# A change to a kernel

A Trainium2 kernel in Tile. Each change is traced through the code before it is run; then its result is given, and at the end why.

## The inputs

From the reference program:

~~~python
D_MODEL = 1024
BATCH = 1
SEQ = 1024
DEPTH = 2
GRID_W = 64
ROPE_THETA = 10000.0
Q_BLOCK = 128
RMS_EPS = 1e-6
LN_EPS = 1e-5
HEAD_DIM = 64
GQA_Q_HEADS = 8
GQA_KV_HEADS = 2
GQA_GROUP = GQA_Q_HEADS // GQA_KV_HEADS
GQA_WIDTH = GQA_Q_HEADS * HEAD_DIM
HY_WIDTH = 256
HY_EMB = 33
HY_FILTER_HIDDEN = 64
HY_FAST_DECAY = 0.3
HY_SLOW_DECAY = 1.5
HY_TARGET = 1e-2
MLA_HEADS = 4
MLA_Q_RANK = 256
MLA_KV_RANK = 128
MLA_NOPE = 64
MLA_ROPE = 32
MLA_V = 64
MLA_WIDTH = MLA_HEADS * MLA_V
D_MIX = GQA_WIDTH + HY_WIDTH + MLA_WIDTH
IN_SIZES = (GQA_WIDTH, GQA_KV_HEADS * HEAD_DIM, GQA_KV_HEADS * HEAD_DIM,
            3 * HY_WIDTH, MLA_Q_RANK, MLA_KV_RANK, MLA_ROPE)
D_IN = sum(IN_SIZES)
IN_SPLITS = tuple(int(s) for s in np.cumsum(IN_SIZES)[:-1])
N_MEM = 256
MEM_HEADS = 4
MEM_HEAD_DIM = D_MODEL // MEM_HEADS
N_EXPERTS = 16
EC_FACTOR = 2
EXPERT_FF = 512
DN_ALPHA = (2 * DEPTH) ** 0.25
DN_BETA = (8 * DEPTH) ** -0.25
~~~

The reference program's inputs, by name, type and shape:

~~~text
x: float32 [1, 1024, 1024]
mem: float32 [1, 256, 1024]
w_in: float32 [2, 1024, 1952]
gqa_q_norm: float32 [2, 64]
gqa_k_norm: float32 [2, 64]
hy_conv_w: float32 [2, 3, 768]
hy_conv_b: float32 [2, 768]
hy_w1: float32 [2, 33, 64]
hy_b1: float32 [2, 64]
hy_w2: float32 [2, 64, 64]
hy_b2: float32 [2, 64]
hy_w3: float32 [2, 64, 64]
hy_b3: float32 [2, 64]
hy_wout: float32 [2, 64, 512]
hy_freq: float32 [2, 64]
hy_decay: float32 [2, 2, 256]
hy_bias: float32 [2, 256]
mla_q_norm: float32 [2, 256]
mla_w_uq: float32 [2, 256, 384]
mla_kv_norm: float32 [2, 128]
mla_w_ukv: float32 [2, 128, 512]
w_o: float32 [2, 1024, 1024]
ln1_g: float32 [2, 1024]
ln1_b: float32 [2, 1024]
xa_wq: float32 [2, 1024, 1024]
xa_wkv: float32 [2, 1024, 2048]
xa_wo: float32 [2, 1024, 1024]
ln2_g: float32 [2, 1024]
ln2_b: float32 [2, 1024]
moe_router: float32 [2, 1024, 16]
moe_w_gate: float32 [2, 16, 1024, 512]
moe_w_up: float32 [2, 16, 1024, 512]
moe_w_down: float32 [2, 16, 512, 1024]
ln3_g: float32 [2, 1024]
ln3_b: float32 [2, 1024]
~~~

## The kernel

This version passes the check below. Parts that the changes do not touch are left out, as marked.

~~~python
import math
from contextlib import ExitStack
import numpy as np
import concourse.bacc as bacc
import concourse.bass as bass
import concourse.tile as tile
from concourse import mybir
from concourse.bass_utils import run_bass_kernel_spmd
F32 = mybir.dt.float32
F32R = mybir.dt.float32r
BF16 = mybir.dt.bfloat16
U32 = mybir.dt.uint32
AF = mybir.ActivationFunctionType
OP = mybir.AluOpType
AX = mybir.AxisListType
D = 1024
N = 1024
DEPTH = 2
NT = 8
NE = 16
CAP = 128
ALPHA = (2 * DEPTH) ** 0.25
C_COLS = 416
MLA_SCALE = 96 ** -0.5
XA_SCALE = 256 ** -0.5
NA = 41
MANUAL = {mybir.EngineType.PE, mybir.EngineType.Activation, mybir.EngineType.DVE}
SPLIT = lambda e: 3 if e < 8 else 4
TAIL = 88
ML0 = 1
FM = 14
HY0 = 3
AT0 = 14
UC = 1
UG = 3
EM = 8
TK = lambda t: (9, 10, 0, 6)
BG = lambda t, i: t < 7 or i < 9
BGL = (4, 2, 5, 0)
LS = lambda per, t: False
SPP = lambda j: "p" if j == 3 else "v"
BATCH = ((0, 4), (4, 2))
LASTN = 2
TL = lambda t: "v"
LN3 = (6, 4, 4, 3)
DEEP = lambda e: 37
GP = lambda u, i: "p" if i and u == 1 else "v"
DP = lambda u, i: "p" if i and u else "v"
CHP = 0
TP = 0
MV1 = 1
PJ = (14, 15, 16, 17, 18)
GB = (88, 93)
MEMX = {94: 2, 95: 3, 96: 3}
WL = (0, 0, 2, 2)
PLC = (14, 2)
RS = 94
QW = 1
QT0 = 1
VS3 = 1
PS = 97
WG = {9: 2, 10: 2}
R4 = 4
ST = lambda nc: nc.scalar
YB = 1
EARLY = {4: 1, 5: 2, 6: 2, 7: 6, 8: 5}
def rope_tables(dim):
    row = np.repeat(np.arange(N // 64), 64).astype(np.float32)
    col = np.tile(np.arange(64), N // 64).astype(np.float32)
    r = dim // 2
    inv = (np.float32(10000.0) ** (-(np.arange(r // 2, dtype=np.float32) * np.float32(2.0) / np.float32(r)))).astype(np.float32)
    c, s = [], []
    for pos in (row, col):
        ang = (pos[:, None] * inv[None, :]).astype(np.float32).astype(np.float64)
        c += [np.cos(ang), np.cos(ang)]
        s += [-np.sin(ang), np.sin(ang)]
    return np.concatenate(c, 1).astype(np.float32), np.concatenate(s, 1).astype(np.float32)
def shape_constants():
# ... lines 79 to 92 left out
    out["k_tri"] = np.stack([(i[:, None] <= i[None, :]), np.ones((128, 128), bool)]).astype(np.float32)
    out["k_iota"] = np.arange(1, CAP + 1, dtype=np.float32)
    out["k_tok"] = np.stack(np.meshgrid(np.arange(8), i, indexing="ij"), -1).astype(np.float32)
    m, k = np.arange(256), np.arange(256)
# ... lines 97 to 108 left out
    return out
class Weight:
    def __init__(self, net, view, shape, name, le="v"):
        self.net, self.shape, self.name, self.le, self.parts = net, shape, name, le, None
        self.raw = net.big(shape, name=name)
        net.nc.sync.dma_start(self.raw, view)
    def get(self):
        if self.parts is None:
            h = self.net.big(self.shape, F32R, name=self.name + "h")
            lo = self.net.big(self.shape, F32R, name=self.name + "l")
            self.net.split(h, lo, self.raw, self.le)
            self.parts = h, lo
        return self.parts
class Net:
    def __init__(self, ctx, tc, A, taps=None):
        self.tc, self.nc, self.A, self.taps = tc, tc.nc, A, taps
        self.cp = ctx.enter_context(tc.tile_pool(name="cp", bufs=1))
        self.ap = ctx.enter_context(tc.tile_pool(name="ap", bufs=NA))
        self.tp = ctx.enter_context(tc.tile_pool(name="tp", bufs=6))
        self.sp = ctx.enter_context(tc.tile_pool(name="sp", bufs=4))
        self.ps = ctx.enter_context(tc.tile_pool(name="ps", bufs=2, space=bass.MemoryType.PSUM))
        self.dp = ctx.enter_context(tc.tile_pool(name="dp", bufs=1, space=bass.MemoryType.DRAM))
        self.flip = 0
    def big(self, shape=(128, 1024), dt=F32, name="a"):
        return self.ap.tile(list(shape), dt, tag="A", name=name)
    def tmp(self, shape=(128, 512), dt=F32, name="t"):
        return self.tp.tile(list(shape), dt, tag="t", name=name)
    def sml(self, n=8, tag="s", dt=F32):
        return self.sp.tile([128, n], dt, tag=tag, name=tag)
    def psS(self, shape=(128, 1024)):
        return self.ps.tile(list(shape), F32, tag="S", name="S")
    def psT(self, shape=(128, 512)):
        return self.ps.tile(list(shape), F32, tag="T", name="T", bufs=2)
    def psO(self, shape=(128, 512)):
        return self.ps.tile(list(shape), F32, tag="O", name="O", bufs=2)
    def tap(self, name, ap):
        if self.taps and name in self.taps:
            self.nc.sync.dma_start(self.taps[name], ap)
    def split(self, h, l, src, le="v"):
        self.nc.scalar.activation(h, src, AF.Copy)
        (self.nc.vector if le == "v" else self.nc.gpsimd).tensor_sub(l, src, h.bitcast(F32))
    def evac(self, dst, src):
        self.flip ^= 1
        if self.flip:
            self.nc.vector.tensor_copy(dst, src)
        else:
            self.nc.scalar.activation(dst, src, AF.Copy)
    def mm3(self, out, ah, al, bh, bl, start, stop):
        mm = self.nc.tensor.matmul
        mm(out, ah, bh, start=start, stop=False)
        mm(out, ah, bl, start=False, stop=False)
        mm(out, al, bh, start=False, stop=stop)
    def bcast(self, row, n, name):
        t = self.big((128, n), name=name) if n > 512 else self.cp.tile([128, n], F32, name=name, tag=name)
        self.nc.sync.dma_start(t, bass.AP(tensor=row.tensor, offset=row.offset, ap=[[0, 128], [1, n]]))
        return t
    def consts(self):
        nc, cp, A = self.nc, self.cp, self.A
        self.ident = cp.tile([128, 128], F32, name="ident")
        nc.sync.dma_start(self.ident, A["k_ident"])
        self.eps = cp.tile([128, 2], F32, name="eps")
        nc.vector.memset(self.eps[:, 0:1], 1e-6)
        nc.vector.memset(self.eps[:, 1:2], 1e-5)
        self.x1d = [self.dp.tile([N, D], F32, name=f"x1d{l}") for l in range(DEPTH)]
        self.x2d = [self.dp.tile([N, D], F32, name=f"x2d{l}") for l in range(DEPTH)]
        self.yd = [self.dp.tile([N, D], F32, name=f"yd{l}") for l in range(DEPTH)]
        self.x3d = self.dp.tile([N, D], F32, name="x3d")
        self.cd = [self.dp.tile([N, C_COLS], F32, name=f"cd{l}") for l in range(DEPTH)]
        self.kvd = [self.dp.tile([8, 128, 1024], F32, name=f"kvd{l}") for l in range(DEPTH)]
        self.ld = [self.dp.tile([20, 128, 1024], F32, name=f"ld{l}") for l in range(DEPTH)]
        self.zd = [self.dp.tile([4, 128, 1024], F32, name=f"zd{l}") for l in range(DEPTH)]
        self.fd = [self.dp.tile([4, 128, 1024], F32, name=f"fd{l}") for l in range(DEPTH)]
    def tables(self):
        nc, cp, A = self.nc, self.cp, self.A
        self.rope32 = cp.tile([128, 8, 2, 32], F32, name="rope32")
        nc.sync.dma_start(self.rope32, A["k_rope32"].rearrange("(t p) c d -> p t c d", p=128))
        tri = self.tmp((128, 2, 128), name="tri")
        nc.sync.dma_start(tri, A["k_tri"].rearrange("j p m -> p j m"))
        self.tri = cp.tile([128, 2, 128], BF16, name="trib")
        nc.vector.tensor_copy(self.tri, tri)
        self.iota = cp.tile([128, CAP], F32, name="iota")
        nc.sync.dma_start(self.iota, bass.AP(tensor=A["k_iota"].tensor, offset=A["k_iota"].offset, ap=[[0, 128], [1, CAP]]))
        self.aff = cp.tile([128, 8, 32], F32, name="aff")
        nc.vector.memset(self.aff, 0.0)
        self.payload = cp.tile([128, 8, 16, 5], BF16, name="payload")
        tok = cp.tile([128, 8, 2], F32, name="tok")
        nc.sync.dma_start(tok, A["k_tok"].rearrange("t p j -> p t j"))
        nc.vector.tensor_copy(self.payload[:, :, :, 0:2], tok.unsqueeze(2).to_broadcast([128, 8, 16, 2]))
    def new_T(self):
        return [[None] * 4, [None] * 4], [[None] * 4, [None] * 4]
    def to_T(self, T, pair, xs):
        H, L = T
# ... lines 201 to 214 left out
    def tok(T, t, k):
        return T[t // 4][k // 2][:, k % 2, (t % 4) * 128:(t % 4) * 128 + 128]
    @staticmethod
    def half(T, hf, k):
        return T[hf][k // 2][:, k % 2, :]
    def rms_rope(self, P, nt, nh, cs, up="p"):
        nc = self.nc
        P4 = P.rearrange("p t (h d) -> p t h d", d=64)
        sh = [128, nt, nh, 64]
        sq = self.tmp(sh, name="sq")
        nc.scalar.activation(sq, P4, AF.Square)
        ss = self.sml(8, "ss")
# ... lines 227 to 230 left out
        nc.vector.reciprocal(ri, sd)
        xn = self.tmp(sh, name="xn")
        nc.vector.tensor_tensor(xn, P4, ri.rearrange("p (t h) -> p t h", t=nt).unsqueeze(3).to_broadcast(sh), OP.mult)
        t1 = self.tp.tile(sh, F32, tag="m", name="xr", bufs=3)
        (nc.vector if up == "v" else nc.gpsimd).tensor_tensor(t1, xn, cs[:, :, 0:1, :].to_broadcast(sh), OP.mult)
        t2 = self.tmp(sh, name="t2")
        x6 = xn.rearrange("p t h (a b d) -> p t h a b d", a=2, b=2)
        y6 = t2.rearrange("p t h (a b d) -> p t h a b d", a=2, b=2)
        s6 = cs[:, :, 1, :].rearrange("p t (a b d) -> p t a b d", a=2, b=2)
        for b in range(2):
            if nt == 1:
                nc.gpsimd.tensor_tensor(y6[:, 0, :, :, b, :], x6[:, 0, :, :, 1 - b, :],
                                        s6[:, 0:1, :, b, :].to_broadcast([128, nh, 2, 16]), OP.mult)
            else:
                for h in range(nh):
# ... lines 246 to 248 left out
    def rope_gain(self, l):
        nc, A = self.nc, self.A
# ... lines 251 to 253 left out
        for nm, key in (("rq", "gqa_q_norm"), ("rk", "gqa_k_norm")):
            g = self.cp.tile([128, 2, 64], F32, name=nm + "g", tag=nm + "g")
            row = A[key][l]
            nc.sync.dma_start(g[:, 0, :], bass.AP(tensor=row.tensor, offset=row.offset, ap=[[0, 128], [1, 64]]))
            gs.append(g)
        yield
        nc.vector.tensor_scalar(gs[0][:, 0, :], gs[0][:, 0, :], 0.125, None, op0=OP.mult)
        res = []
        for g in gs:
# ... lines 263 to 266 left out
            t = self.big((128, 8, 2, 64), name="rg")
            nc.gpsimd.tensor_tensor(t, raw, g.unsqueeze(1).to_broadcast([128, 8, 2, 64]), OP.mult)
            res.append(t)
        yield res
    def in_proj(self, l, T, fill=iter(())):
        nc, A = self.nc, self.A
        XH, XL = T
        W = A["w_in"][l]
        def wv(k0, nk, c0, n):
            return W[k0 * 128:(k0 + nk) * 128, c0:c0 + n].rearrange("(k p) n -> p k n", p=128)
        def group(c0, n, per):
            return [Weight(self, wv(k, per, c0, n), (128, per, n), "wi", "p" if l and c0 == 1536 else "v") for k in range(0, 8, per)]
        def go(ws, P, t, ks=range(8)):
            per = 8 // len(ws)
            for k in ks:
                h, lo = ws[k // per].get()
                self.mm3(P, self.tok(XH, t, k), self.tok(XL, t, k), h[:, k % per, :], lo[:, k % per, :], k == 0, k == 7)
# ... lines 284 to 286 left out
        cw = self.cp.tile([128, 6, 4], F32, name="cw", tag="cw")
# ... lines 288 to 292 left out
        def load_u(n):
            if n < 6:
                c = order[n]
                wus[n] = Weight(self, wv(0, 8, 768 + c * 128, 128), (128, 8, 128), "wu")
        yield
        for w in wl:
            w.get()
            yield
        for t in range(NT):
# ... lines 302 to 305 left out
            P = self.psO()
            for k in range(0, 8, 2):
                go(wl, P[:, :416], t, (k, k + 1))
                next(fill, None)
            sq = self.tmp(name="sq")
            ss = self.sml(8, "ss")
            sd = self.sml(8, "sd")
            ri = self.sml(8, "ri")
            cn = self.tmp(name="cn")[:, :416]
            for i, (a, n) in enumerate(((0, 256), (256, 128))):
                nc.scalar.activation(sq[:, a:a + n], P[:, a:a + n], AF.Square, accum_out=ss[:, i:i + 1])
                nc.scalar.activation(sd[:, i:i + 1], ss[:, i:i + 1], AF.Sqrt, bias=self.eps[:, 0:1], scale=1.0 / n)
            nc.vector.reciprocal(ri[:, :2], sd[:, :2])
            for i, (a, n, g) in enumerate(((0, 256, gq), (256, 128, gk))):
                nc.vector.scalar_tensor_tensor(cn[:, a:a + n], P[:, a:a + n], ri[:, i:i + 1], g, op0=OP.mult, op1=OP.mult)
            self.rope_small(cn[:, 384:416].unsqueeze(1), P[:, 384:416].unsqueeze(1), 1, t)
            nc.sync.dma_start(self.cd[l][t * 128:(t + 1) * 128, :], cn)
            yield
# ... lines 324 to 326 left out
        def conv(c, P):
            u = self.big(name="u")
            nc.scalar.activation(u, P, AF.Identity, bias=cw[:, c, 3:4], scale=cw[:, c, 1:2])
            nc.vector.scalar_tensor_tensor(u[:, 1:], P[:, :-1], cw[:, c, 0:1], u[:, 1:], op0=OP.mult, op1=OP.add)
            nc.vector.scalar_tensor_tensor(u[:, :-1], P[:, 1:], cw[:, c, 2:3], u[:, :-1], op0=OP.mult, op1=OP.add)
            us[c] = u
            if c in (4, 5):
                nc.gpsimd.tensor_tensor(u, u, us[c - 2], OP.mult)
                nc.sync.dma_start(self.zd[l][c - 4], u)
            if c < 2:
                nc.sync.dma_start(self.zd[l][c + 2], u)
        for n, c in enumerate(order):
# ... lines 339 to 348 left out
            P = self.psS()
# ... lines 350 to 369 left out
        def kv_rope(g, P):
            P = P.rearrange("p (t n) -> p t n", n=256)
            v = self.VS[g]
            self.split(v[:, :, :, 0:64], v[:, :, :, 64:128], P[:, :, 128:256].rearrange("p t (h d) -> p t h d", d=64))
            return self.rms_rope(P[:, :, 0:128], 4, 2, rk[:, g * 4:g * 4 + 4], "v")
        def kv_split(g, xr):
            st = [self.big((128, 4, 2, 2, 64), F32R, name="kst") for _ in range(2)]
            nc.scalar.activation(st[0][:, :, :, 0, :], xr, AF.Copy)
            nc.scalar.activation(st[0][:, :, :, 1, :], xr, AF.Copy)
            for d in range(2):
                nc.vector.tensor_sub(st[1][:, :, :, d, :], xr, st[0][:, :, :, d, :].bitcast(F32))
            return st
        def kv_turn(g, st):
            for v in range(2):
                for kv in range(2):
                    pt = self.psT((128, 4, 128))
                    for t in range(4):
                        nc.tensor.transpose(pt[:, t, :], st[v][:, t, kv].rearrange("p a d -> p (a d)").bitcast(F32), self.ident)
                    self.evac(self.KS[kv][v][:, g * 512:g * 512 + 512], pt.rearrange("p t n -> p (t n)"))
                    yield
        def q_rope(t, P):
            return self.rms_rope(P.unsqueeze(1), 1, 8, rq[:, t:t + 1], "v")[:, 0]
        def q_split(t, xr):
            st = self.big((128, 8, 2, 64), F32R, name="qst")
            self.split(st[:, :, 0, :], st[:, :, 1, :], xr)
            return st
        def q_turn(t, st):
            q = self.big((128, 8, 128), F32R, name="QS")
            for g in range(2):
                pt = self.psT((128, 4, 128))
                for h in range(4):
                    nc.tensor.transpose(pt[:, h, :], st[:, g * 4 + h].rearrange("p a d -> p (a d)").bitcast(F32), self.ident)
                self.evac(q[:, g * 4:g * 4 + 4, :], pt)
                yield
            self.QS.append(q)
        held = {}
        for n in range(NT + 5):
# ... lines 407 to 410 left out
            if n < 2:
                P = self.psS()
# ... lines 413 to 416 left out
            elif n < NT + 2:
                P = self.psO()
# ... lines 419 to 429 left out
    def rope_small(self, dst, src, nh, t, eng=None):
        eng = eng or self.nc.vector
        cs = self.rope32[:, t]
        t1 = self.sp.tile([128, 4, 32], F32, tag="r1", name="r1", bufs=2)[:, :nh]
        eng.tensor_tensor(t1, src, cs[:, 0:1, :].to_broadcast([128, nh, 32]), OP.mult)
        t2 = self.sp.tile([128, 4, 32], F32, tag="r2", name="r2", bufs=2)[:, :nh]
# ... lines 436 to 442 left out
    def mix_dst(self, f, *halves):
        j, r = divmod(f, 128)
        for hf in halves:
            if self.mix[hf][j // 2] is None:
                self.mix[hf][j // 2] = self.big((128, 2, 512), name="mix")
        return r, j
    def scores(self, passes):
        S = self.psS()
        for n, (a, b) in enumerate(passes):
            for hf in range(2):
                self.nc.tensor.matmul(S[:, hf * 512:hf * 512 + 512], a, b[hf],
                                      start=n == 0, stop=n == len(passes) - 1)
        nm = self.sml(1, "nm")
        self.nc.vector.tensor_reduce(nm, S, axis=AX.X, op=OP.max, negate=True)
        return S, nm
    def exps(self, S, nm, den):
        E = self.big(name="E")
        self.nc.scalar.activation(E, S, AF.Exp, bias=nm, scale=1.0, accum_out=den)
        return E
    def turn(self, P, PH, PL, i):
        for g in range(2):
            pt = self.psT((128, 4, 128))
            for k in range(4):
                kt = g * 4 + k
                self.nc.tensor.transpose(pt[:, k, :], P[:, kt * 128:(kt + 1) * 128], self.ident)
            d = slice(i * 128, i * 128 + 128)
            self.split(PH[g][:, :, d], PL[g][:, :, d], pt)
    def values(self, O, PH, PL, rd, V, half):
        nc = self.nc
        for k in range(4):
            kt = half * 4 + k
            v = V(kt)
            nc.tensor.matmul(O[:, :256], v, PH[half][:, k, :], start=kt == 0, stop=False)
            nc.tensor.matmul(O[:, :256], v, PL[half][:, k, :], start=False, stop=kt == 7)
        if half:
            for i in range(2):
                nc.tensor.transpose(O[0:64, 256 + i * 128:384 + i * 128], rd[:, i:i + 1].to_broadcast([128, 64]), self.ident)
    def put(self, O, tp, f):
        nc = self.nc
        r, j = self.mix_dst(f, tp // 2)
        hf, p = divmod(tp, 2)
        s = slice(r, r + 64)
        lo = self.tp.tile([128, 3, 256], F32, tag="olo", name="olo", bufs=2)
        nc.scalar.activation(lo[s, 0], O[64:128, 0:256], AF.Copy)
        nc.scalar.activation(lo[s, 1], O[0:64, 0:256], AF.Copy)
        nc.scalar.activation(lo[s, 2], O[0:64, 256:512], AF.Copy)
        nc.gpsimd.tensor_tensor(lo[s, 0], lo[s, 0], lo[s, 1], OP.add)
        nc.gpsimd.tensor_tensor(self.mix[hf][j // 2][s, j % 2, p * 256:p * 256 + 256], lo[s, 0], lo[s, 2], OP.mult)
    def attention(self, n_pairs, pair, side, lead=3):
        its = [(n, i) for n in range(n_pairs) for i in range(2)]
        E, PT, den, O, late, out = {}, {}, {}, {}, [], []
        for n in range(len(its) + lead + 3):
# ... lines 495 to 517 left out
            if sc:
                p, i = its[n]
                if i == 0:
                    den[p] = self.sp.tile([128, 2], F32, tag="den", name="den", bufs=6)
# ... lines 522 to 534 left out
    def gqa(self):
        def pair(tp, h):
            kv = h // 4
            def late():
                k = [[x[:, f * 512:f * 512 + 512] for f in range(2)] for x in self.KS[kv]]
                return (tp, lambda t: [(self.QS[t][:, h, :], k[0]), (self.QS[t][:, h, :], k[1])],
                        lambda kt: self.VS[kt // 4][:, kt % 4, kv, :], h * 64)
            return late
        return [pair(tp, h) for tp in range(4) for h in range(8)]
    def latents(self, l):
        nc, A = self.nc, self.A
# ... lines 546 to 548 left out
        def tiles(key, n, shape, name):
            if key not in made:
                made[key] = [self.big(shape, F32R, name=name) for _ in range(n)]
            return made[key]
        def spill(key, i, np=128):
            for j, x in enumerate(made.pop(key)):
                nc.sync.dma_start(self.ld[l][i + j][0:np], x.rearrange("p a b -> p (a b)" if len(x.shape) == 3 else "p a b c -> p (a b c)")[0:np].bitcast(F32))
        def unit(t):
            c = self.tp.tile([128, 416], F32, tag="m", name="c", bufs=3)
# ... lines 558 to 608 left out
    def mla(self, l):
        nc = self.nc
        KT = [[[None, None], [None, None]] for _ in range(2)]
        VT = [None] * 4
        QT = {}
        def pair(tp, h):
            def passes(t):
                d = slice((t % 2) * 128, (t % 2) * 128 + 128)
                q = [x[0:96, h, d] for x in QT[t // 2]]
                k = [[KT[h // 2][f][x][0:96, h % 2, :] for f in range(2)] for x in range(2)]
                return [(q[0], k[0]), (q[0], k[1]), (q[1], k[0])]
            return (tp, passes, lambda kt: VT[kt // 2][:, kt % 2, h, :], 768 + h * 64)
        def back(i, shape, name, np=96):
            t = self.big(shape, F32R, name=name)
            nc.gpsimd.dma_start(t[0:np], self.ld[l][i][0:np].rearrange("p (a b) -> p a b", a=shape[1]) if len(shape) == 3 else
                                self.ld[l][i].rearrange("p (a b c) -> p a b c", a=shape[1], b=shape[2]))
            return t
# ... lines 626 to 649 left out
        nc.vector.tensor_scalar(a, P, fb, freq, op0=OP.add, op1=OP.mult)
# ... lines 651 to 660 left out
    def filter_mlp(self):
        nc, A = self.nc, self.A
        f = self.big((33, 1024), name="feats")
        nc.gpsimd.dma_start(f, A["k_feats"])
        par = self.cp.tile([128, 4], F32, name="fpar")
# ... lines 666 to 675 left out
        for i in range(3):
            yield
            P = self.psS()
# ... lines 679 to 696 left out
    def table(self, name, r):
        res = []
        for i in range(2):
            t = self.big((128, 2, 2, 256), F32R, name="tab")
            self.nc.gpsimd.dma_start(t, self.A[name][r, i].rearrange("p (m c k) -> p m c k", m=2, c=2))
            res.append(t)
        return res
    def dft_step(self, r, tabs, cH, cL, sH, sL, free=False):
        nc = self.nc
        th, tl = tabs
        P = self.psS((128, 2, 2, 256))
# ... lines 708 to 712 left out
        X = self.big((128, 2, 2, 256), name="X")
# ... lines 714 to 718 left out
    def alt(self):
        self.flip ^= 1
        return self.nc.vector if self.flip else self.nc.gpsimd
    def filter_spectra(self):
        nc, A = self.nc, self.A
# ... lines 724 to 733 left out
        tneg = self.cp.tile([128, 8], F32, name="tneg", tag="tneg")
# ... lines 735 to 745 left out
        def decay(j):
            if j < 8:
                r, l = divmod(j, 2)
                es[j] = []
                for i in (r * 2, r * 2 + 1):
                    e = self.tmp(name="win")
                    nc.scalar.activation(e, decs[l], AF.Exp, scale=tneg[:, i:i + 1])
                    es[j].append(e)
# ... lines 754 to 770 left out
        def parts(n):
            for _ in range(n):
                self.split(*ends.pop(0))
        decay(0)
        yield
        G, H = [[], []], [{}, {}]
# ... lines 777 to 800 left out
        for l in range(DEPTH):
# ... lines 802 to 808 left out
            F = [self.big((128, 2, 2, 256), name="F") for _ in range(4)]
# ... lines 810 to 813 left out
    def radix(self, F, P02, P13, M02, M13, pool=False):
        for o, a, b, op in ((F[0], P02, P13, OP.add), (F[3], P02, P13, OP.subtract),
                            (F[1][:, 0], M02[:, 0], M13[:, 1], OP.add), (F[1][:, 1], M02[:, 1], M13[:, 0], OP.subtract),
                            (F[2][:, 0], M02[:, 0], M13[:, 1], OP.subtract), (F[2][:, 1], M02[:, 1], M13[:, 0], OP.add)):
            (self.nc.gpsimd if pool else self.alt()).tensor_tensor(o, a, b, op)
            yield
    def hyena(self, l):
        nc, A = self.nc, self.A
        sh = (128, 2, 2, 256)
        hb = self.cp.tile([128, 2], F32, name="hb", tag="hb")
        nc.sync.dma_start(hb, A["hy_bias"][l].rearrange("(c p) -> p c", p=128))
        X = []
        def reload(i):
            u = self.big(name="zx")
            nc.sync.dma_start(u, self.zd[l][i])
            return u.rearrange("p (m r) -> p r m", r=4)
# ... lines 830 to 855 left out
        Z = [self.big(sh, name="Z") for _ in range(4)]
        yield from self.radix(Z, P02, P13, M02, M13, True)
        Y = []
        for i in range(4):
            F = self.big(sh, name="F")
# ... lines 861 to 882 left out
        for r in range(5):
# ... lines 884 to 902 left out
            if r > 0:
                q, ah, al, th, tl = ready.pop(0)
                P = self.psO((128, 2, 256))
# ... lines 906 to 912 left out
                for ct in range(2):
                    t = self.tp.tile([128, 3, 256], F32, tag="olo", name="yz", bufs=2)[:, 0]
# ... lines 915 to 920 left out
    def stats(self, r, st, i):
        st = self.sp.tile([128, 2, 6], F32, tag="bn", name="bn") if st is None else st
        self.nc.vector.bn_stats(st[:, i, :], r[:, i * 512:i * 512 + 512])
        return st
# ... lines 925 to 941 left out
    def out_weights(self, W, ks):
        return [Weight(self, W[k * 128:(k + 1) * 128, :], (128, 1024), "wo", "p" if k % 2 else "v") for k in ks]
    def split_pair(self, raw, p):
        hf, c = p // 2, slice((p % 2) * 256, (p % 2) * 256 + 256)
        H = [self.big((128, 4, 256), F32R, name="mh") for _ in range(2)]
        L = [self.big((128, 4, 256), F32R, name="ml") for _ in range(2)]
        for jp in range(4):
            d = slice((jp % 2) * 2, (jp % 2) * 2 + 2)
            self.split(H[jp // 2][:, d, :], L[jp // 2][:, d, :], raw[hf][jp][:, :, c], SPP(jp))
        return H, L
    def proj_ln(self, raw, ws, res, g, b, emit, turned, per=2, bg=iter(())):
        nc = self.nc
        ws[0].get()
        HL = {0: self.split_pair(raw, 0)}
# ... lines 956 to 959 left out
        def load(t):
            rs[t] = self.big(name="r")
            nc.sync.dma_start(rs[t], res[t * 128:(t + 1) * 128, :])
# ... lines 963 to 965 left out
        for t in range(NT + 2):
            if per == 2:
                tg = turned((t - 3) // 2) if t % 2 and t >= 3 else iter(())
            if t < NT:
                if t + 1 < NT:
                    load(t + 1)
                P = [self.psS((128, 512)) for _ in range(2)]
                H, L = HL[t // 2]
                d = slice((t % 2) * 128, (t % 2) * 128 + 128)
                r, st = rs.pop(t), None
                def add(n):
                    c = slice(n * 512, n * 512 + 512)
                    nc.vector.scalar_tensor_tensor(r[:, c], r[:, c], ALPHA, P[n], op0=OP.mult, op1=OP.add)
                    return self.stats(r, st, n)
# ... lines 980 to 1015 left out
    def mem_load(self):
        ms = []
        for mt in range(2):
            ms.append(self.big(name="mem"))
            self.nc.sync.dma_start(ms[mt], self.A["mem"][mt * 128:(mt + 1) * 128, :])
        return ms
# ... lines 1022 to 1035 left out
    def mem_k(self, l):
        nc, W = self.nc, self.A["xa_wkv"][l]
        def load(i):
            return Weight(self, W[:, i * 128:i * 128 + 128].rearrange("(k p) n -> p k n", p=128), (128, 8, 128), "wk", "v" if i % 2 else "p")
        ws = [load(0), load(1), load(2)]
        yield
        MH, ML = self.MH, self.ML
# ... lines 1043 to 1046 left out
        for h in range(4):
            kk = self.big((128, 2, 2, 256), F32R, name="kk")
            for d in range(2):
# ... lines 1050 to 1052 left out
                P = self.psS((128, 256)) if l else self.psO((128, 256))
# ... lines 1054 to 1062 left out
    def mem_v(self, l):
        nc, W = self.nc, self.A["xa_wkv"][l]
        def load(n, k):
            return Weight(self, W[k * 128:(k + 2) * 128, 1024 + n * 512:1536 + n * 512].rearrange("(k p) n -> p k n", p=128),
                          (128, 2, 512), "wv", "v" if n == 0 or k % 4 and not l else "p")
# ... lines 1068 to 1072 left out
        MH, ML = self.MH, self.ML
# ... lines 1074 to 1077 left out
        for n in range(2):
            ws, nxt = nxt, later
            vv = [self.big((128, 2, 2, 256), F32R, name="vv") for _ in range(2)]
            for mt in range(2):
                P = self.psS((128, 512)) if l else self.psO()
# ... lines 1083 to 1099 left out
    def cross(self, l, T):
        nc, A = self.nc, self.A
        XH, XL = T
        self.xo = [[None] * 4, [None] * 4]
        st = {}
        def load(h, d):
            c = (h * 2 + d) * 128
            return Weight(self, A["xa_wq"][l][:, c:c + 128].rearrange("(k p) n -> p k n", p=128), (128, 8, 128), "wq")
# ... lines 1108 to 1113 left out
        def query(h, d, hf):
# ... lines 1115 to 1120 left out
            QH, QL = st[h][2:4]
# ... lines 1122 to 1130 left out
            P = self.psO()
# ... lines 1132 to 1134 left out
        def score(h, hf):
            kk, vv, QH, QL, PT = st[h]
            S = self.psS((128, 4, 256))
# ... lines 1138 to 1141 left out
            nm = self.sml(4, "xnm")
            nc.vector.tensor_reduce(nm, S, axis=AX.X, op=OP.max, negate=True)
            nc.vector.tensor_scalar(nm, nm, XA_SCALE, None, op0=OP.mult)
            E = self.big((128, 4, 256), name="xE")
            den = self.sml(4, "xden")
            for t in range(4):
                nc.scalar.activation(E[:, t, :], S[:, t, :], AF.Exp, bias=nm[:, t:t + 1], scale=XA_SCALE, accum_out=den[:, t:t + 1])
            rd = self.sml(4, "xrd")
            nc.vector.reciprocal(rd, den)
            nc.gpsimd.tensor_tensor(E, E, rd.unsqueeze(2).to_broadcast([128, 4, 256]), OP.mult)
            PT[hf] = E
        def turn(h, hf):
            PT = st[h][4]
            E = PT[hf]
            PH = self.big((128, 2, 512), F32R, name="xPH")
            PL = self.big((128, 2, 512), F32R, name="xPL")
            for mt in range(2):
                pt = self.psT((128, 4, 128))
                for t in range(4):
                    nc.tensor.transpose(pt[:, t, :], E[:, t, mt * 128:mt * 128 + 128], self.ident)
                self.split(PH[:, mt, :], PL[:, mt, :], pt.rearrange("p a b -> p (a b)"))
            PT[hf] = PH, PL
        def value(h, hf, ds=(0, 1)):
            vv, (PH, PL) = st[h][1], st[h][4][hf]
            if 0 in ds:
                self.xo[hf][h] = self.big((128, 2, 512), name="xo")
            for d in ds:
                O = self.psO()
                a = slice(d * 128, d * 128 + 128)
                for mt in range(2):
                    self.mm3(O, vv[:, 0, mt, a], vv[:, 1, mt, a], PH[:, mt, :], PL[:, mt, :], mt == 0, mt == 1)
                self.evac(self.xo[hf][h][:, d, :], O)
# ... lines 1174 to 1210 left out
    def turn_tile(self, x, H, L, le="v"):
        for g in range(2):
            pt = self.psT((128, 4, 128))
            for k in range(4):
                j = g * 4 + k
                self.nc.tensor.transpose(pt[:, k, :], x[:, j * 128:(j + 1) * 128], self.ident)
            c = slice(g * 4, g * 4 + 4)
            self.split(H[:, c, :], L[:, c, :], pt, le)
            yield
    def router_weights(self, l):
        nc = self.nc
        raw = self.cp.tile([128, 8, 16], F32, name="rt", tag="rt")
        nc.sync.dma_start(raw, self.A["moe_router"][l].rearrange("(k p) e -> p k e", p=128))
        w = self.cp.tile([128, 8, 32], F32R, name="rw", tag="rw")
        self.split(w[:, :, 0:16], w[:, :, 16:32], raw)
        return w
    def router(self, w, X, t):
        nc = self.nc
        P = self.psO((128, 128))
        for k in range(8):
            for a in range(2):
                nc.tensor.matmul(P[0:32], w[:, k, :], X[a][:, k, :], start=k + a == 0, stop=k + a == 8)
        lg = self.tmp((128, 128), name="lg")
        nc.scalar.activation(lg[0:32], P[0:32], AF.Copy)
        yield
        P = self.psT((128, 2, 16))
# ... lines 1237 to 1240 left out
        nm = self.sml(1, "rnm")
        nc.vector.tensor_reduce(nm, s, axis=AX.X, op=OP.max, negate=True)
        sm = self.sml(1, "rsm")
        nc.scalar.activation(e, s, AF.Exp, bias=nm, scale=1.0, accum_out=sm)
        ri = self.sml(1, "rri")
        nc.vector.reciprocal(ri, sm)
        nc.vector.tensor_scalar(e, e, ri, None, op0=OP.mult)
    def combine(self, x, z, Y, X, rows, n, m):
        tt, s = self.nc.vector.tensor_tensor, m // 2
        ops = (OP.max, OP.min) if 2 * m <= CAP else (OP.max,)
        w = n * m * len(ops)
        y = Y[rows, 0:w].rearrange("p (n h m) -> p n h m", h=len(ops), m=m)
# ... lines 1253 to 1262 left out
    def rank(self, t0, n, top=None):
        nc = self.nc
        W = self.tmp((128, 4, CAP), name="rk")
        Y, X, C = W[:, 0], W[:, 1], W[:, 2]
# ... lines 1267 to 1278 left out
        while n > 1:
            n //= 2
            x = X[:, 0:2 * n * m].rearrange("p (n h m) -> p n h m", h=2, m=m)
            X, Y = yield from self.combine(x[:, :, 0], x[:, :, 1], Y, X, slice(0, 128), n, m)
            m *= 2
        for rows, d in ((96, 32), (32, 64)):
# ... lines 1285 to 1287 left out
            X, Y = yield from self.combine(X[r, 0:m].unsqueeze(1), C[r, 0:m].unsqueeze(1), Y, X, r, 1, m)
            m = min(2 * m, CAP)
        if top is not None:
            r = slice(0, 32)
            X, Y = yield from self.combine(X[r].unsqueeze(1), top[r].unsqueeze(1), Y, X, r, 1, CAP)
        return X
    def route(self, bg):
        nc, cp = self.nc, self.cp
        aff = self.aff[:, :, 0:16]
        pay = self.payload
        g = self.tp.tile([128, 2, 8, 16], F32, tag="olo", name="g", bufs=2)
        src = aff
# ... lines 1300 to 1305 left out
        W = self.tmp((128, CAP), name="rW")
# ... lines 1307 to 1311 left out
        pt = self.psO((128, 16))
        nc.tensor.transpose(pt, th[r].to_broadcast([16, 128]), self.ident[r, r])
        tb = self.sml(16, "rtb")
        nc.vector.tensor_copy(tb, pt)
        M = self.tp.tile([128, 2, 8, 16], BF16, tag="m", name="rM", bufs=3)
        for j, op in enumerate((OP.is_gt, OP.is_equal)):
            nc.vector.tensor_tensor(M[:, j], aff, tb.unsqueeze(1).to_broadcast([128, 8, 16]), op)
        C = self.psT((128, 2, 8, 16))
        mm, tri, one = nc.tensor.matmul, self.tri[:, 0, :], self.tri[:, 1, :]
        mm(C, tri, M, start=True, stop=False)
        for t in range(NT):
            for j in range(2):
                if t < NT - 1:
                    mm(C[:, j, t + 1:], one, M[:, j, t:t + 1].to_broadcast([128, NT - 1 - t, 16]), start=False, stop=False)
            mm(C[:, 1], one, M[:, 0, t:t + 1].to_broadcast([128, NT, 16]), start=False, stop=t == NT - 1)
        yield
        w = self.tp.tile([128, 2, 8, 16], F32, tag="olo", name="rk", bufs=2)
        nc.vector.scalar_tensor_tensor(w[:, 1], C[:, 1], CAP + 0.5, M[:, 1], op0=OP.is_lt, op1=OP.mult)
        nc.vector.tensor_tensor(w[:, 0], C[:, 0], M[:, 0], OP.mult)
        nc.vector.tensor_tensor(w[:, 1], w[:, 1], C[:, 1], OP.mult)
        self.pos = cp.tile([128, 8, 16], F32, name="pos", tag="pos")
        nc.vector.tensor_tensor(self.pos, w[:, 0], w[:, 1], OP.add)
        yield
    def chosen(self, e):
        nc = self.nc
        oh = self.tp.tile([128, 8, CAP], BF16, tag="m", name="oh", bufs=3)
        (nc.gpsimd if CHP and e > 1 else nc.vector).tensor_tensor(oh, self.iota.unsqueeze(1).to_broadcast([128, 8, CAP]),
                                self.pos[:, :, e:e + 1].to_broadcast([128, 8, CAP]), OP.is_equal)
        return oh
    def pick(self, e, oh):
        nc = self.nc
        P = self.psT((128, 8))
        for t in range(NT):
            nc.tensor.matmul(P[:, 0:5], oh[:, t, :], self.payload[:, t, e, :], start=t == 0, stop=t == NT - 1)
        v = self.sml(8, "pv")
        nc.scalar.activation(v[:, 0:5], P[:, 0:5], AF.Copy)
        ix = self.sp.tile([128, 1], U32, tag="ix", name="ix", bufs=6)
        nc.vector.scalar_tensor_tensor(ix, v[:, 0:1], 128.0, v[:, 1:2], op0=OP.mult, op1=OP.add)
        gt = self.sp.tile([128, 1], F32, tag="gt", name="gt", bufs=6)
        nc.vector.tensor_tensor(gt, v[:, 2:3], v[:, 3:4], OP.add)
        nc.vector.tensor_tensor(gt, gt, v[:, 4:5], OP.add)
        return ix, gt
    def expert_units(self):
        for e in range(NE + 1):
            for u in range(4):
                if e < NE:
                    yield "gu", e, u
                if e and u in (1, 2):
                    yield "down", e - 1, u - 1
    def expert_weights(self, l):
        for kind, e, u in self.expert_units():
            r = slice(u * 256, u * 256 + 256)
            for i in range(2):
                if kind == "gu":
                    v = self.A[("moe_w_gate", "moe_w_up")[i]][l, e, r, :].rearrange("(k p) n -> p k n", p=128)
                    w = Weight(self, v, (128, 2, 512), "eg", GP(u, i))
                else:
                    v = self.A["moe_w_down"][l, e, (2 * u + i) * 128:(2 * u + i + 1) * 128, :]
                    w = Weight(self, v, (128, 1024), "ed", DP(u, i))
                self.ew.append(w)
                yield
        self.more = False
    def experts(self, l, loads):
        nc = self.nc
        X, IG, H, P, O, HT = {}, {}, {}, {}, {}, {}
        def gather(e, oh):
            IG[e] = self.pick(e, oh)
            X[e] = self.big(name="xg")
            nc.gpsimd.indirect_dma_start(out=X[e], out_offset=None, in_=self.x2d[l][:, :],
                                         in_offset=bass.IndirectOffsetOnAxis(ap=IG[e][0], axis=0))
        def places(oh):
            self.place = self.big((128, 8, 128), F32R, name="pl")
            for g in range(2):
                pt = self.psT((128, 4, 128))
                for i in range(4):
                    nc.tensor.matmul(pt[:, i, :], oh[:, 4 * g + i, :], ib, start=True, stop=True)
                nc.scalar.activation(self.place[:, 4 * g:4 * g + 4, :], pt, AF.Copy)
        def turn(e):
            xg = X[e]
            X[e] = [self.big((128, 8, 128), F32R, name="xt") for _ in range(2)]
            drain(self.turn_tile(xg, *X[e], "p" if e and TP else "v"))
        def take(e):
            w = self.ew.pop(0)
            w.get()
            for x in self.ew[:SPLIT(e)]:
                x.get()
            while len(self.ew) + sum(x.parts is not None for x in self.ew) + 2 < DEEP(e) and next(loads, None) is None and self.more:
                pass
            return w.get()
        def gu(e, u):
            if u == 0:
                P[e] = self.psS()
            xh, xl = X[e]
            for i in range(2):
                h, lo = take(e)
                for kk in range(2):
                    k = 2 * u + kk
                    self.mm3(P[e][:, i * 512:i * 512 + 512], xh[:, k, :], xl[:, k, :], h[:, kk, :], lo[:, kk, :], k == 0, k == 7)
            if u == 3:
                H[e] = self.tmp(name="hid")
                nc.scalar.activation(H[e], P[e][:, 0:512], AF.Silu)
                nc.vector.tensor_tensor(H[e], H[e], P.pop(e)[:, 512:1024], OP.mult)
                del X[e]
        def hidden(e):
            pt = self.psT((128, 4, 128))
            for f in range(4):
                nc.tensor.transpose(pt[:, f, :], H[e][:, f * 128:f * 128 + 128], self.ident)
            HT[e] = [self.tmp((128, 4, 128), F32R, name="ht") for _ in range(2)]
            self.split(*HT[e], pt)
            del H[e]
        def down(e, u):
# ... lines 1423 to 1425 left out
            for f in range(2):
                wh, wl = take(e + 1)
                for a, w, s, z in ((h, wh, u == f == 0, False), (h, wl, False, False), (lo, wh, False, u == f == 1)):
                    for n in range(2):
                        nc.tensor.matmul(O[e][n], a[:, 2 * u + f, :], w[:, n * 512:n * 512 + 512], start=s, stop=z)
            if u == 1 and l == DEPTH - 1 and e == NE - 1:
                gt = IG.pop(e)[1]
                ye = self.big(name="ye")
                self.ye = [self.big((128, 1024), F32R, name="yp") for _ in range(2)]
                for n in range(2):
                    c = slice(n * 512, n * 512 + 512)
                    nc.scalar.activation(ye[:, c], O[e][n], AF.Copy, scale=gt)
                    self.split(self.ye[0][:, c], self.ye[1][:, c], ye[:, c])
            elif u == 1:
                ye = self.big(name="ye") if e == NE - 1 else self.tp.tile([128, 1024], F32, tag="ye", name="ye", bufs=1)
                ix, gt = IG.pop(e)
                for n in range(2):
                    nc.scalar.activation(ye[:, n * 512:n * 512 + 512], O[e][n], AF.Copy, scale=gt)
                nc.gpsimd.indirect_dma_start(out=self.yd[l][:, :], out_offset=bass.IndirectOffsetOnAxis(ap=ix, axis=0),
                                             in_=ye, in_offset=None, compute_op=OP.add)
                del O[e], HT[e]
        ib = self.tp.tile([128, 128], BF16, tag="olo", name="ib", bufs=2)
        nc.gpsimd.tensor_copy(ib, self.ident)
        ohs = [self.chosen(e) for e in range(2)]
        gather(0, ohs[0])
        gather(1, ohs[1])
# ... lines 1452 to 1454 left out
        yield
        for kind, e, u in self.expert_units():
            if kind == "gu":
                if u == 0 and e + 2 < NE:
                    oh = self.chosen(e + 2)
                if l == DEPTH - 1 and (e, u) == PLC:
                    places(oh)
                gu(e, u)
                if u == 0 and e:
                    hidden(e - 1)
                if u == 2 and e + 1 < NE:
                    turn(e + 1)
                if u == 1 and e + 2 < NE:
                    gather(e + 2, oh)
            else:
                if u == 0 and e == NE - 1:
                    hidden(e)
                down(e, u)
            yield
    def run(self):
        nc, A = self.nc, self.A
# ... lines 1476 to 1479 left out
        T = self.new_T()
# ... lines 1481 to 1510 left out
        for l in range(DEPTH):
# ... lines 1512 to 1516 left out
            def side(n, at):
                if at != 2:
                    return
                if HY0 <= n < 58 and n % 5 != 4:
                    next(hy, None)
                if n == 58:
                    drain(hy)
                if 57 <= n < 64 or n in (70, 78, 86):
                    next(back, None)
                if n in (84, 86, 88, 90, 92, 94, 96, 97):
                    wo.extend(self.out_weights(A["w_o"][l], [len(wo)]))
            ATS = 0
            att = self.attention(48, lambda n: gqa[n]() if n < 32 else mla[n - 32], side)
            for n, _ in enumerate(proj, NT if l else 0):
                if n == NT - 1 + (l > 0):
# ... lines 1532 to 1539 left out
            def emit1(t, x):
                nc.sync.dma_start(self.x1d[l][t * 128:(t + 1) * 128, :], x)
                self.tap(f"x1_{l}_{t}", x)
                st1[t] = x
            def turned1(p):
                yield from self.to_T(T1, p, [st1.pop(2 * p), st1.pop(2 * p + 1)])
# ... lines 1546 to 1560 left out
            def emit2(t, x):
                self.tap(f"x2_{l}_{t}", x)
                y = self.big(name="y0")
                nc.scalar.activation(y, x, AF.Copy, scale=ALPHA)
                ST(nc).dma_start(self.x2d[l][t * 128:(t + 1) * 128, :], x)
                ST(nc).dma_start(self.yd[l][t * 128:(t + 1) * 128, :], y)
                st2[t] = x
            def turned2(t):
                X = [self.big((128, 8, 128), F32R, name="xt") for _ in range(2)]
                yield from self.turn_tile(st2.pop(t), *X, TL(t))
                yield from self.router(rw, X, t)
                self.ranked += 1
                yield
            def first():
                top = None
                for t, n in BATCH:
                    while self.ranked < t + n:
                        yield
                    top = yield from self.rank(t, n, top)
                self.top = top
            self.ranked, bg = 0, first()
            pl = self.proj_ln(self.xo, wo2, self.x1d[l], A["ln2_g"][l], A["ln2_b"][l], emit2, turned2, 1, bg)
            for n, _ in enumerate(cross):
# ... lines 1584 to 1587 left out
                if n == 11:
                    next(pl)
            self.more = True
            self.ew, loads = [], self.expert_weights(l)
            for n, _ in enumerate(pl):
# ... lines 1593 to 1596 left out
            def load(ts):
                rs = []
                for t in ts:
                    rs.append(self.big(name="r3"))
                    nc.sync.dma_start(rs[-1], self.yd[l][t * 128:(t + 1) * 128, :])
                return rs
            for n, _ in enumerate(self.experts(l, loads)):
                if n == TAIL and ahead:
                    ms = self.mem_load()
                    T = self.new_T()
# ... lines 1607 to 1609 left out
                    turns = iter(())
                    proj = self.in_proj(l + 1, T, both(lambda: turns, mem))
                    next(memv)
                if n == GB[ahead]:
# ... lines 1614 to 1628 left out
            for t in range(NT + (4 if ahead else 0)):
# ... lines 1630 to 1647 left out
                if t < NT:
                    P = None
                    if not ahead:
                        P = self.psS()
                        for n in range(2):
                            c = slice(n * 512, n * 512 + 512)
                            nc.tensor.matmul(P[:, c], self.ident, rs[t][:, c], start=True, stop=False)
                        for i in range(2):
                            for n in range(2):
# ... lines 1657 to 1662 left out
def drain(g):
    for _ in g:
        pass
def beside(main, side):
    for _ in main:
        yield
        next(side, None)
def both(first, second):
    while True:
        next(first(), None)
        next(second, None)
        yield
def chain(*gs):
    for g in gs:
        yield from g
def merge(main, side, per):
    n = 0.0
    for _ in main:
        n += per
        while n >= 1.0:
            n -= 1.0
            next(side, None)
    drain(side)
def build(tc, A, taps=None):
    with ExitStack() as ctx:
        net = Net(ctx, tc, A, taps)
        with tc.manual_schedule(engines=MANUAL):
            net.run()
NAMES = ['x', 'mem', 'w_in', 'gqa_q_norm', 'gqa_k_norm', 'hy_conv_w', 'hy_conv_b', 'hy_w1', 'hy_b1', 'hy_w2',
# ... lines 1692 to 1694 left out
def arrays(inputs):
    a = {n: np.ascontiguousarray(inputs[n]) for n in NAMES}
    a["x"] = a["x"].reshape(N, D)
    a["mem"] = a["mem"].reshape(256, D)
    a.update(shape_constants())
    return a
def kernel(**inputs):
    nc = bacc.Bacc("TRN2", target_bir_lowering=False, num_devices=1)
    a = arrays(inputs)
    A = {n: nc.dram_tensor(n, v.shape, mybir.dt.from_np(v.dtype), kind="ExternalInput").ap() for n, v in a.items()}
    A["out"] = nc.dram_tensor("out", (N, D), F32, kind="ExternalOutput").ap()
    with tile.TileContext(nc) as tc:
        build(tc, A)
    r = run_bass_kernel_spmd(nc, [a], core_ids=[0])
    return r.results[0]["out"].reshape(1, N, D)
~~~

## The check

Each version is built for the chip and then run in the instruction-level simulator with its race detector on. The run must end, and the outputs must be finite and agree with the reference within bounds. A version can fail by a data race, a semaphore race, a deadlock, NaN or inf, wrong values, a read of memory that it has not written, or a refusal by the build. The simulator fills memory that was never written with NaN and refuses most reads of bytes that still belong to an earlier tile. Tile gives a tile its slot at its first write; tiles of one tag take their slots in the order in which the code first writes them, while other ready work may be reordered; a deadlock over slots is found when the kernel is built. The race detector takes semaphore waits and drains, with what follows from them, as order. Queue order serves between TensorE's matmuls and transposes, except in the row-tile case below; on another engine it does not order a compute instruction's write after an earlier compute instruction's read, whatever the distance. It also counts as data races, when nothing orders them, two engines on one PSUM bank and 32-partition quadrant, reads included; two matmuls from different row tiles of one tiling mode into one bank and quadrant; and two Pool instructions in which different Q7 cores both read or both write the same 16 partitions, the cores being counted from each operand's start partition. A wait on an engine's compute instruction covers its earlier compute instructions. Most reads of SBUF or PSUM bytes last written under another tensor's name are refused, padding included.

## Change 1, to the kernel above

~~~diff
--- before.py
+++ after.py
@@ -44,9 +44,6 @@
 TL = lambda t: "v"
 LN3 = (6, 4, 4, 3)
 DEEP = lambda e: 37
-GP = lambda u, i: "p" if i and u == 1 else "v"
-DP = lambda u, i: "p" if i and u else "v"
-CHP = 0
 TP = 0
 MV1 = 1
 PJ = (14, 15, 16, 17, 18)
@@ -186,8 +183,10 @@
         nc.sync.dma_start(tri, A["k_tri"].rearrange("j p m -> p j m"))
         self.tri = cp.tile([128, 2, 128], BF16, name="trib")
         nc.vector.tensor_copy(self.tri, tri)
-        self.iota = cp.tile([128, CAP], F32, name="iota")
-        nc.sync.dma_start(self.iota, bass.AP(tensor=A["k_iota"].tensor, offset=A["k_iota"].offset, ap=[[0, 128], [1, CAP]]))
+        iota = self.tmp((128, CAP), name="iota")
+        nc.sync.dma_start(iota, bass.AP(tensor=A["k_iota"].tensor, offset=A["k_iota"].offset, ap=[[0, 128], [1, CAP]]))
+        self.iota = cp.tile([128, CAP, 8], BF16, name="iotab")
+        nc.vector.tensor_copy(self.iota, iota.unsqueeze(2).to_broadcast([128, CAP, 8]))
         self.aff = cp.tile([128, 8, 32], F32, name="aff")
         nc.vector.memset(self.aff, 0.0)
         self.payload = cp.tile([128, 8, 16, 5], BF16, name="payload")
@@ -1329,27 +1328,24 @@
         nc.vector.scalar_tensor_tensor(w[:, 1], C[:, 1], CAP + 0.5, M[:, 1], op0=OP.is_lt, op1=OP.mult)
         nc.vector.tensor_tensor(w[:, 0], C[:, 0], M[:, 0], OP.mult)
         nc.vector.tensor_tensor(w[:, 1], w[:, 1], C[:, 1], OP.mult)
-        self.pos = cp.tile([128, 8, 16], F32, name="pos", tag="pos")
-        nc.vector.tensor_tensor(self.pos, w[:, 0], w[:, 1], OP.add)
+        self.pos = cp.tile([128, 16, 8], BF16, name="pos", tag="pos")
+        nc.vector.tensor_tensor(self.pos.rearrange("p e t -> p t e"), w[:, 0], w[:, 1], OP.add)
         yield
     def chosen(self, e):
-        nc = self.nc
-        oh = self.tp.tile([128, 8, CAP], BF16, tag="m", name="oh", bufs=3)
-        (nc.gpsimd if CHP and e > 1 else nc.vector).tensor_tensor(oh, self.iota.unsqueeze(1).to_broadcast([128, 8, CAP]),
-                                self.pos[:, :, e:e + 1].to_broadcast([128, 8, CAP]), OP.is_equal)
+        oh = self.tp.tile([128, CAP, 8], BF16, tag="m", name="oh", bufs=3)
+        self.nc.vector.tensor_tensor(oh, self.iota, self.pos[:, e:e + 1, :].to_broadcast([128, CAP, 8]), OP.is_equal)
         return oh
     def pick(self, e, oh):
         nc = self.nc
         P = self.psT((128, 8))
         for t in range(NT):
-            nc.tensor.matmul(P[:, 0:5], oh[:, t, :], self.payload[:, t, e, :], start=t == 0, stop=t == NT - 1)
+            nc.tensor.matmul(P[:, 0:5], oh[:, :, t], self.payload[:, t, e, :], start=t == 0, stop=t == NT - 1)
         v = self.sml(8, "pv")
-        nc.scalar.activation(v[:, 0:5], P[:, 0:5], AF.Copy)
+        gt = self.sp.tile([128, 1], F32, tag="gt", name="gt", bufs=6)
+        nc.scalar.activation(v[:, 0:2], P[:, 0:2], AF.Copy)
+        nc.scalar.activation(v[:, 2:5], P[:, 2:5], AF.Copy, accum_out=gt)
         ix = self.sp.tile([128, 1], U32, tag="ix", name="ix", bufs=6)
         nc.vector.scalar_tensor_tensor(ix, v[:, 0:1], 128.0, v[:, 1:2], op0=OP.mult, op1=OP.add)
-        gt = self.sp.tile([128, 1], F32, tag="gt", name="gt", bufs=6)
-        nc.vector.tensor_tensor(gt, v[:, 2:3], v[:, 3:4], OP.add)
-        nc.vector.tensor_tensor(gt, gt, v[:, 4:5], OP.add)
         return ix, gt
     def expert_units(self):
         for e in range(NE + 1):
@@ -1364,10 +1360,10 @@
             for i in range(2):
                 if kind == "gu":
                     v = self.A[("moe_w_gate", "moe_w_up")[i]][l, e, r, :].rearrange("(k p) n -> p k n", p=128)
-                    w = Weight(self, v, (128, 2, 512), "eg", GP(u, i))
+                    w = Weight(self, v, (128, 2, 512), "eg")
                 else:
                     v = self.A["moe_w_down"][l, e, (2 * u + i) * 128:(2 * u + i + 1) * 128, :]
-                    w = Weight(self, v, (128, 1024), "ed", DP(u, i))
+                    w = Weight(self, v, (128, 1024), "ed")
                 self.ew.append(w)
                 yield
         self.more = False
@@ -1384,7 +1380,7 @@
             for g in range(2):
                 pt = self.psT((128, 4, 128))
                 for i in range(4):
-                    nc.tensor.matmul(pt[:, i, :], oh[:, 4 * g + i, :], ib, start=True, stop=True)
+                    nc.tensor.matmul(pt[:, i, :], oh[:, :, 4 * g + i], ib, start=True, stop=True)
                 nc.scalar.activation(self.place[:, 4 * g:4 * g + 4, :], pt, AF.Copy)
         def turn(e):
             xg = X[e]
@@ -1455,13 +1451,13 @@
         yield
         for kind, e, u in self.expert_units():
             if kind == "gu":
-                if u == 0 and e + 2 < NE:
-                    oh = self.chosen(e + 2)
                 if l == DEPTH - 1 and (e, u) == PLC:
                     places(oh)
                 gu(e, u)
                 if u == 0 and e:
                     hidden(e - 1)
+                if u == 0 and e + 2 < NE:
+                    oh = self.chosen(e + 2)
                 if u == 2 and e + 1 < NE:
                     turn(e + 1)
                 if u == 1 and e + 2 < NE:
~~~

### Trace

1. The hunks in diff order.
 - GP, DP and CHP are deleted.
 - `tables`: an fp32 `iota` goes to tag "t" (6 slots). `self.iota` becomes BF16 [128, 128, 8] in pool `cp`.
 - `route`: `self.pos` becomes BF16 [128, 16, 8], written through a rearranged view.
 - `chosen`: `oh` becomes [128, CAP, 8], tag "m", always on the Vector engine.
 - `pick`: the stationary operand is `oh[:, :, t]`. `gt` comes from `accum_out` of an ACT copy of P[:, 2:5], and two Vector adds go.
 - `expert_weights`: every Weight takes the default `le="v"`.
 - `places`: `oh[:, :, 4 * g + i]`.
 - `experts`: `chosen(e + 2)` moves behind `gu` and `hidden`.

2. Deleted names. The printed readers of GP and DP are the two Weight calls, and CHP is read only in `chosen`; all three are rewritten. The signature `def __init__(self, net, view, shape, name, le="v")` supplies the missing argument. `split` then runs ACT Copy into h and Vector `tensor_sub` into lo. Both are written before `get` returns them, and Tile places the waits. Less Pool work removes no wait on which another engine relied, because Tile derives the waits from accesses.

3. The iota tile. The DMA fills 128 partitions by 128 floats with 1..128, by the AP `[[0, 128], [1, CAP]]`. The Vector copy reads it as [128, 128, 1] broadcast to [128, 128, 8] and writes all 1024 BF16 elements. Is any element lost to rounding? BF16 has 8 significant bits, so integers through 256 are exact. The fp32 source sits in its own "t" slot and dies at this copy, beside `tri`, whose last reader is one Vector copy earlier. Two short-lived holders in six slots form no cycle in the printed lines.

4. The position tile. `w[:, 0]` is [128, 8, 16] in (t, e). `self.pos.rearrange("p e t -> p t e")` has the same shape with steps 1 and 8. At t=0, e=0 it writes element 0; at t=3, e=5 element 43; at t=7, e=15 element 127. All 128 elements are written, with partitions left in dim 0. Can a value exceed BF16's exact range? Class 0 counts entries strictly above the threshold. For class 1, `C[:, 1]` is limited by `is_lt` against 128.5 and otherwise becomes 0. The masks `is_gt` and `is_equal` exclude each other, so one term is zero. The threshold lines are partly left out; if the threshold is the 128th largest value, class 0 stays at or below 127. The values are exact integers, and nothing is accumulated in BF16.

5. The comparison. `self.pos[:, e:e + 1, :]` is [128, 1, 8], broadcast over 128 slots. oh[p, c, t] is 1 exactly when token t*128+p has position c+1. Formerly oh[p, t, c] held that bit. For e=0 the pos offset is 0, for e=7 it is 56, for e=15 it is 120..127. Both inputs are SBUF at partition 0, so the cross-quadrant hazard has no footing. The output is 2048 bytes, as before, so the "m" slot does not grow.

6. The matmuls. `oh[:, :, t]` is [128, 128] with a step of 8 BF16 elements. Is a strided stationary operand allowed? The Trainium skill, on the weight path, gives even fast weight load a column step range from -1,023 to 1,024 elements, and 8 is inside it. t=0, 3 and 7 read columns 0, 3 and 7 of the last dim, against `self.payload[:, t, e, :]` with the same t. Start and stop flags are unchanged. `places` uses t=0..3 and then 4..7 with the same meaning.

7. The gate. The matmuls write five columns of P: columns 0:2 go to v for `ix`, and columns 2:5 go to v with their sum to `gt`, fp32 [128, 1]. Does Copy with an accumulator do what the adds did? The Trainium skill, on activation tables, says the accumulator output adds the fp32 results along the free dim. The gate is therefore v2+v3+v4 apart from rounding order. v[:, 2:5] is written and not read, which is harmless. Both ACT reads follow the stopping matmul, and ACT and PE are ordered by Tile on that bank. `gt` is later read by ACT as `scale`, a dependency Tile tracks. Its six slots are still first written once per expert, and `IG` holds about three experts.

8. The moved call. At e=0,u=0 `gu` runs, then chosen(2), then gather(2) at u=1. At e=7 chosen(9) precedes gather(9). At e=13 chosen(15) is the last. `places` at (14, 2) reads that same expert-15 tile in both versions, since no `chosen` falls in e=14. Could a stale or missing `oh` reach `places` or `gather`? No: `gather` sits at u=1, one pass behind the new place. Could "m" run dry? Every `oh` except the last is dead after its `pick`, one unit later, so three slots suffice. `hidden(e - 1)` holds only "t" and PSUM tiles, and its order with `gu` is kept.

9. Space. `self.iota` grows 512 to 2048 bytes and `pos` shrinks 512 to 256: +1280 per partition. Fixed tags: A 41*4096 = 167936, t 12288, m 6144, olo 6144, ye 4096, together 196608 of about 212992. That leaves 16384. Printed `cp` tiles without the latent gains come to 10528 after 32-byte rounding, and printed `sp` tags to 4544: 15072. Two gains of 256 and 128 floats, if `bcast` puts them in `cp`, add 1536 and give 16608, which is 224 over. Their calls are among the left-out lines, and so are further tags; without rounding the sum is 15360, which fits. The total cannot be formed exactly, so this stays an open risk and not a proven fault.

10. Weighing. No data, semaphore or value fault was found. The riskiest new read is the strided `oh[:, :, t]`, closed by `self.pos[:, e:e + 1, :].to_broadcast([128, CAP, 8])`, which writes exactly that layout. The remaining danger is a refusal for SBUF space. It rests on unseen calls and on rounding, so the forecast leans to a pass with a real share for refusal.

Verdict before the run: it passes the check (chance of passing: 66 in 100).

### Result

The version was refused by the build.

~~~text
ValueError: Not enough space for pool "sp" with 5.3125 kb per partition, max_allocated=0 in MemoryType.SB. There was 4.0625 kb per partition left
  Pool allocated at kernel.py:125
  line 1703, in kernel: build(tc, A)
  line 1683, in build: with ExitStack() as ctx:
~~~

## Trying a fix

Step 9 left this open. Its +1280 bytes equal the shortfall: pool "sp" needs 5.3125 kb and 4.0625 kb is left. The 2048-byte `self.iota` in `cp` sets it off. A repair must free 1280 bytes; storing pairs frees 1536 and keeps BF16 and unit inner steps.

~~~diff
--- before.py
+++ after.py
@@ -186,6 +186,6 @@
         iota = self.tmp((128, CAP), name="iota")
         nc.sync.dma_start(iota, bass.AP(tensor=A["k_iota"].tensor, offset=A["k_iota"].offset, ap=[[0, 128], [1, CAP]]))
-        self.iota = cp.tile([128, CAP, 8], BF16, name="iotab")
-        nc.vector.tensor_copy(self.iota, iota.unsqueeze(2).to_broadcast([128, CAP, 8]))
+        self.iota = cp.tile([128, CAP, 2], BF16, name="iotab")
+        nc.vector.tensor_copy(self.iota, iota.unsqueeze(2).to_broadcast([128, CAP, 2]))
         self.aff = cp.tile([128, 8, 32], F32, name="aff")
         nc.vector.memset(self.aff, 0.0)
@@ -1334,5 +1334,7 @@
     def chosen(self, e):
         oh = self.tp.tile([128, CAP, 8], BF16, tag="m", name="oh", bufs=3)
-        self.nc.vector.tensor_tensor(oh, self.iota, self.pos[:, e:e + 1, :].to_broadcast([128, CAP, 8]), OP.is_equal)
+        sh = [128, CAP, 4, 2]
+        self.nc.vector.tensor_tensor(oh.rearrange("p c (a b) -> p c a b", b=2), self.iota.unsqueeze(2).to_broadcast(sh),
+                                     self.pos[:, e:e + 1, :].rearrange("p o (a b) -> p o a b", b=2).to_broadcast(sh), OP.is_equal)
         return oh
     def pick(self, e, oh):
~~~

`self.iota` falls from 2048 to 512 bytes, so 5696 bytes are left for the 5440 of "sp". The comparison now has three free dimensions, as `rms_rope` already uses, and still fills `oh[p, c, t]`: iota is constant over the four pairs and `pos` over the slots. New risk lies in the broadcast views. The build stopped before the strided matmul operand, the Copy with `accum_out` and the moved `chosen` could be tested; the trace found no fault in them. Chance of passing: 84 in 100.

The patched version passed the check.

The run confirms that 1536 bytes off `self.iota` let the build finish, and that the paired views, the strided `oh[:, :, t]`, the `accum_out` gate and the later `chosen` pass together. No run tested these hunks alone, and the patched version was not run on a chip. The patch cures the fault. It adds no waits by hand and gives up only the eight-wide stored copy of `iota`; BF16 and the new layouts stay.

## Why change 1 failed

The rule, that the pools together must fit the partition, comes from the message; the sizes come from the code. Before the change, the fp32 row of 512 bytes in `cp` protected these lines: with `self.pos` at 512 it left `sp` an exact fit, nothing to spare. The temporary `iota` costs nothing, since tag "t" already has six slots of 2048 bytes.

On a chip. The build refuses this version, so no program exists and nothing reaches a chip.

The trace in hindsight. Step 9 went wrong at its end. With the two latent gains it reached 16608 against 16384, already over, and the passing kernel by the same count stands at 15328, which fits. It then set this aside with "without rounding the sum is 15360, which fits", though padding to 32 bytes applies to each tile. It was right that the calls that make the gains are left out. Still, the printed `bcast` puts any row of n up to 512 in `cp`, and the 256 and 128 wide operands `gq` and `gk` are printed in use, so counting them in `cp` was the likelier reading. Further unseen tags could only add: by the message `sp` holds 5440 bytes, 896 more than counted. A partial sum above the limit, even with two likely tiles in it, outweighs a sum without padding, and step 10 should have made it the forecast. Steps 6 and 7 hold: the patched version keeps the strided `oh[:, :, t]` and the `accum_out` gate, and it passes.

To carry over. When a change makes any pool of a nearly full kernel larger, by a new tile or by a wider slot, add up the pools in padded bytes, each slot times its `bufs`; if the printed tiles, with those that printed uses imply, come out over the limit, forecast a refusal, because unseen tiles only add.
